# A change to a kernel

A Trainium2 kernel in Tile. Each change is traced through the code before it is run; then its result is given, and at the end why.

## The inputs

From the reference program:

~~~python
D_MODEL = 1024
BATCH = 1
SEQ = 256
DEPTH = 2
EPS = 1e-6
ROPE_THETA = 10000.0
NEG_INF = -1e30
D_FF = 2816
N_BRANCH = 3
MIX_WIDTH = 512
MLA_HEADS = 8
MLA_Q_RANK = 256
MLA_KV_RANK = 128
MLA_NOPE = 64
MLA_ROPE = 32
MLA_V = 64
MLA_QK = MLA_NOPE + MLA_ROPE
ATTN_BLOCK_Q = 128
GDN_HEADS = 4
GDN_DK = 128
GDN_DV = 128
GDN_CONV = 4
GDN_CHUNK = 64
MOBA_HEADS = 8
MOBA_DH = 64
MOBA_BLOCK = 256
MOBA_TOPK = 3
MOBA_QCHUNK = 64
IN_SPLITS = (
    MLA_Q_RANK,
    MLA_KV_RANK,
    MLA_ROPE,
    GDN_HEADS * GDN_DK,
    GDN_HEADS * GDN_DK,
    GDN_HEADS * GDN_DV,
    GDN_HEADS,
    GDN_HEADS,
    GDN_HEADS * GDN_DV,
    3 * MOBA_HEADS * MOBA_DH,
    N_BRANCH * D_MODEL,
)
D_IN = sum(IN_SPLITS)
SC_GROUPS = 8
SC_WIDTH = 512
SC_WIDTH_CONV = 3
CF_GROUPS = 8
CF_WIDTH = 512
CF_WIDTH_CONV = 31
EV_IN = 3 * SC_WIDTH + 2 * CF_WIDTH
EV_OUT_IN = SC_WIDTH + CF_WIDTH
LRU_HEADS = 8
LRU_WIDTH = 512
LRU_BLOCK = LRU_WIDTH // LRU_HEADS
LRU_CONV = 4
LRU_C = 8.0
def setup_inputs(seed=0):
    out = dict(first_inputs(seed))
    for name, value in second_inputs(seed + 1).items():
        if name != "x":
            out[name + "_2"] = value
    return out
def setup_inputs(seed=0):
    import zlib
    import numpy as np
    out = dict(_drawn_inputs(seed))
    spreads = {}
    factors = {'ffa_norm': 2.938,
     'mla_cq_norm': 8.0,
     'mla_ckv_norm': 8.0,
     'mla_q_norm': 8.0,
     'mla_k_norm': 8.0,
     'gdn_out_norm': 4.845,
     'moba_q_norm': 8.0,
     'moba_k_norm': 8.0,
     'ffb_norm': 3.761,
     'ev_cf_conv_b_2': 20.542,
     'ev_cf_ln_g_2': 21.388,
     'ev_cf_ln_b_2': 64.0,
     'od_lru_conv_b_2': 200.0,
     'od_lru_ba_2': 200.0,
     'od_lru_bx_2': 200.0,
     'od_q_norm_g_2': 143.672,
     'od_k_norm_g_2': 154.743,
     'ffn_conv_b_2': 64.0,
     'mix_norm_g_2': 2.86,
     'ffn_norm_g_2': 8.0,
     'od_lru_wa_2': 47.504,
     'od_lru_wx_2': 29.104,
     'od_lru_lam_2': 48.304,
     'od_lru_conv_w_2': 8.0}
    for name, (base, spread) in spreads.items():
        noise = np.random.default_rng([zlib.crc32(name.encode()), seed]).standard_normal(out[name].shape)
        drawn = base * np.exp(spread * noise) if base else spread * noise
        out[name] = jnp.asarray(drawn.astype(out[name].dtype))
    for name, factor in factors.items():
        out[name] = (out[name] * factor).astype(out[name].dtype)
    return out
~~~

## The kernel

This version passes the check below. Parts that the changes do not touch are left out, as marked.

~~~python
from contextlib import ExitStack
import numpy as np
import concourse.bass as bass
import concourse.tile as tile
from concourse import mybir
from concourse._compat import with_exitstack
F32 = mybir.dt.float32
F32R = mybir.dt.float32r
I32 = mybir.dt.int32
AF = mybir.ActivationFunctionType
OP = mybir.AluOpType
AX = mybir.AxisListType.X
S, D, DFF = 256, 1024, 2816
KD, KF = D // 128, DFF // 128
EPS = 1e-6
NEG = -1e30
MAGIC = float(0x5F3759DF)
DILS = ((128, 1), (512, 4), (2048, 16))
# ... lines 19 to 25 stand in the diff
    return [[(c, c + 256)] for c in starts]
_FF_IN = _mixed(*(o + c * 256 for c in range(11) for o in (0, DFF)))
_OUT = _runs((0, D))
def _rows(chunks, *kts):
    cuts = [(sum(kts[:i]), k) for i, k in enumerate(kts)]
    return [(c, cut) for c in chunks for cut in cuts]
STREAMS = {
    "ffa_w_in": _rows(_FF_IN, 8),
    "ffa_w_out": _rows(_OUT, *DOWN_KT),
    "w_in": _rows([[(0, 416), (1952, 1960)]] + [[(c, c + 512)] for c in range(2472, 4008, 512)], 4, 4)
            + _rows(_runs((416, 1952), (1960, 2472), (4008, 7080)), 8),
    "mla_w_uq": _rows([[(0, 768)]], 2),
    "mla_w_ukv": _rows([[(0, 1024)]], 1),
    "w_branch": [([(c, c + 512)], (4 * n, 4)) for n in range(3) for c in (0, 512)],
    "w_out": _rows(_OUT, 8),
    "ffb_w_in": _rows(_FF_IN, 8),
    "ffb_w_out": _rows(_OUT, *DOWN_KT),
    "ev_w_in_2": _rows(_runs((0, 2560)), 8),
    "ev_w_out_2": [(c, (k, 4)) for k in (0, 4) for c in _OUT],
    "od_w_in_2": _rows(_runs((0, 1024)), 8)
                 + [x for c in range(1024, 3328, 768)
                    for x in _rows([[(c, c + 512)]], 4, 4) + _rows(_runs((c + 512, c + 768)), 8)],
    "od_w_out_2": [(c, (k, n)) for k, n in ((0, 4), (4, 2)) for c in _OUT],
    "ffn_w_gate_2": _rows(_runs((0, DFF)), 8),
    "ffn_w_up_2": _rows(_runs((0, DFF)), 8),
    "ffn_w_down_2": _rows(_OUT, *DOWN_KT),
}
W_MOBA, W_GDN, W_Z, W_GATES = 2, 8, 14, 16
def _pack(w, chunks):
    layers, n = w.shape[0], w.shape[-1]
    w = w.reshape(layers, -1, 128, n)
    parts = []
    for l in range(layers):
        for pieces, (k0, kk) in chunks:
            v = np.concatenate([w[l, k0:k0 + kk, :, a:b] for a, b in pieces], axis=2)
            parts.append(v.transpose(1, 0, 2).reshape(-1))
    return np.concatenate(parts)
def _lay_out_params(inp):
    cols = []
    def chan(a):
        a = np.asarray(a).reshape(-1, 128)
        cols.append(a.T)
    def taps(a):
        k, c = a.shape
        cols.append(a.reshape(k, c // 128, 128).transpose(2, 1, 0).reshape(128, -1))
    def row(a):
        cols.append(np.broadcast_to(np.asarray(a).reshape(1, -1), (128, np.asarray(a).size)))
    def pad(a):
        c = np.zeros((128, 1), np.float32)
        c[:a.size, 0] = a
        cols.append(c)
    at = {}
    def put(name, f, a):
        at[name] = sum(c.shape[1] for c in cols)
        f(a)
    put("ffa_norm0", chan, inp["ffa_norm"][0])
    put("first", chan, inp["ffa_norm"][1])
    at["ffa_norm1"] = at["first"]
    for l in range(2):
        for nm in ("mix_norm", "ffb_norm", "mla_cq_norm", "mla_ckv_norm"):
            put(f"{nm}{l}", chan, inp[nm][l])
        for nm in ("mla_q_norm", "mla_k_norm"):
            put(f"{nm}{l}", pad, inp[nm][l])
            put(f"{nm}_rope{l}", row, inp[nm][l][64:96])
        for nm in ("moba_q_norm", "moba_k_norm", "gdn_a_log", "gdn_dt_bias"):
            put(f"{nm}{l}", row, inp[nm][l])
        put(f"gdn_conv{l}", taps, inp["gdn_conv"][l])
# ... lines 93 to 99 left out
    swapped = np.asarray(inp["ev_cf_conv_w_2"][0])[TAPS_HERE:TAPS_PE]
# ... lines 101 to 112 left out
def _constants():
# ... lines 114 to 116 left out
    def put(name, a):
        at[name] = sum(c.shape[1] for c in cols)
        cols.append(np.asarray(a, f).reshape(128, -1))
# ... lines 120 to 143 left out
def _all(gen):
    while True:
        try:
            next(gen)
        except StopIteration as e:
            return e.value
def _mix(main, fill, ratio):
    due = 0.0
    while True:
# ... lines 153 to 157 left out
        while due >= 1:
            due -= 1
            next(fill, None)
def _weave(*gens):
    gens = list(gens)
    while gens:
# ... lines 164 to 170 left out
def _chain(*gens):
    for g in gens:
        for _ in g:
            yield
class _Net:
# ... lines 176 to 180 left out
        ps = bass.MemoryType.PSUM
# ... lines 182 to 197 left out
    def ps(self, name="pm"):
# ... lines 199 to 201 left out
    def chunk(self, name, i, between=None):
        nc = self.nc
        if (name, i) in self.early:
            return self.early.pop((name, i))
        chunks = [(kt, sum(b - a for a, b in cols)) for cols, (_, kt) in STREAMS[name]]
        sizes = [128 * kt * cols for kt, cols in chunks]
        layer, j = divmod(i, len(chunks))
        off = layer * sum(sizes) + sum(sizes[:j])
# ... lines 210 to 216 left out
        step = WPIECE // cols
        for k0 in range(0, kt, step):
            kk = min(step, kt - k0)
            m = kk * cols
            if between is not None:
                between(k0)
                nc.sync.dma_start(out=st[:, k0 * cols:k0 * cols + m], in_=src(k0 * cols, m))
            s = st[:, k0 * cols:k0 * cols + m]
            hi = self.whl.tile([128, WPIECE], F32R, tag="whi", name="whi")
            lo = self.whl.tile([128, WPIECE], F32R, tag="wlo", name="wlo")
            self.hi = nc.scalar.activation(hi[:, :m], s, AF.Copy).ins
            nc.vector.tensor_tensor(lo[:, :m], s, hi[:, :m].bitcast(F32), op=OP.subtract)
            v = lambda t: t[:, :m].rearrange("p (k c) -> p k c", k=kk)
            pieces.append((k0, kk, v(hi), v(lo)))
        return pieces
    def lazy(self, name, i):
        nc = self.nc
        chunks = [(kt, sum(b - a for a, b in cols)) for cols, (_, kt) in STREAMS[name]]
        off = sum(128 * kt * cols for kt, cols in chunks[:i])
        kt, cols = chunks[i]
        step = WPIECE // cols
        got = []
        def load():
            got.append(self.wst.tile([128, WMAX], F32, tag="st", name="st"))
            nc.sync.dma_start(out=got[0][:, :kt * cols], in_=bass.AP(
                tensor=self.w[name].tensor, offset=off, ap=[[kt * cols, 128], [1, kt * cols]]))
        def part(k0):
            def high():
                kk = min(step, kt - k0)
                m = kk * cols
                src = got[0][:, k0 * cols:k0 * cols + m]
                hi = self.whl.tile([128, WPIECE], F32R, tag="whi", name="whi")
                lo = self.whl.tile([128, WPIECE], F32R, tag="wlo", name="wlo")
                nc.scalar.activation(hi[:, :m], src, AF.Copy)
                v = lambda t: t[:, :m].rearrange("p (k c) -> p k c", k=kk)
                def low():
                    nc.vector.tensor_tensor(lo[:, :m], src, hi[:, :m].bitcast(F32), op=OP.subtract)
                return (k0, kk, v(hi), v(lo)), low
            return high
        return load, [part(k0) for k0 in range(0, kt, step)]
# ... lines 257 to 261 left out
    def train(self, calls):
        last = None
        for out, a, b, kw in calls:
            if last is None:
                last = self.nc.tensor.matmul(out, a, b, **kw).ins
            else:
                with self.tc.issue_after(last):
                    last = self.nc.tensor.matmul(out, a, b, **kw).ins
    def split(self, hi, lo, src, scale=None):
        nc = self.nc
        if scale is None:
            nc.scalar.activation(hi, src, AF.Copy)
            nc.vector.tensor_tensor(lo, src, hi.bitcast(F32), op=OP.subtract)
        else:
            nc.scalar.activation(hi, src, AF.Copy, scale=scale)
            nc.vector.scalar_tensor_tensor(lo, src, scale, hi.bitcast(F32), op0=OP.mult, op1=OP.subtract)
    def rsqrt(self, v, n, name="rs"):
# ... lines 279 to 284 left out
        for _ in range(3):
# ... lines 286 to 305 left out
    def rows(self, cols, name):
# ... lines 307 to 333 left out
    def stats(self, row=True):
# ... lines 335 to 344 left out
        if row:
            self.R = self.rows(self.rc, "R")
    def xs(self, k):
        return self.xh[:, k, :], self.xl[:, k, :]
    def gather_T(self, p, xs, pieces, first, last, col=0, blocks=2):
        for k0, kk, hi, lo in pieces:
            for b in range(blocks):
                c = slice(col + b * 128, col + (b + 1) * 128)
                for k in range(kk):
                    self.mm3(p[:, b * S:(b + 1) * S], (hi[:, k, c], lo[:, k, c]), xs(k0 + k),
                             first == k0 + k and b == 0, last == k0 + k, skip_group_check=True)
                yield
    def gather_pair(self, ps, xx, pieces, first, last):
        mm = self.nc.tensor.matmul
        for k0, kk, hi, lo in pieces:
            for b, p in enumerate(ps):
                c = slice(b * 128, (b + 1) * 128)
                for k in range(kk):
                    x = xx[:, k0 + k - first]
                    mm(p, hi[:, k, c], x.rearrange("p e s -> p (e s)"), start=first == k0 + k, stop=False,
                       skip_group_check=True)
                    mm(p[:, S:], lo[:, k, c], x[:, 0, :], start=False, stop=last == k0 + k, skip_group_check=True)
    def proj_pair(self, name, i, get, nm):
        ps = [get(nm) for _ in range(2)]
        self.gather_pair(ps, self.xx, self.chunk(name, i), 0, KD - 1)
        return ps
    def gather_nat(self, p, xs, pieces, first, last, cols):
        for k0, kk, hi, lo in pieces:
            for t in range(2):
                for k in range(kk):
                    x = [a[:, t * 128:(t + 1) * 128] for a in xs(k0 + k)]
                    self.mm3(p[:, t * cols:(t + 1) * cols], x, (hi[:, k, :], lo[:, k, :]),
                             first == k0 + k and t == 0, last == k0 + k, skip_group_check=True)
                yield
    def proj_T(self, name, i, nm="pp"):
        p = self.pa(nm)
        yield from self.gather_T(p, self.xs, self.chunk(name, i), 0, KD - 1)
        return p
    def proj_nat(self, name, i, cols, nm="pn"):
        p = self.pa(nm)
        yield from self.gather_nat(p, self.xs, self.chunk(name, i), 0, KD - 1, cols)
        return p
    def wide_nat(self, name, i, cols, nm="pn"):
        ps = [self.pa(nm) for _ in range(2)]
        for j in range(2):
            for k0, kk, hi, lo in self.chunk(name, i + j):
                for t in range(2):
                    for k in range(kk):
                        m = 4 * j + k0 + k
                        x = [a[:, t * 128:(t + 1) * 128] for a in self.xs(m)]
                        self.mm3(ps[t][:, :cols], x, (hi[:, k, :], lo[:, k, :]), m == 0, m == KD - 1)
# ... lines 396 to 399 left out
    def residual(self, gain, name, layer, kts, xs, scale=None):
# ... lines 401 to 403 left out
        for c in range(4):
            pair = not callable(xs) and c < 3
            p = [self.pa("pr") for _ in range(2)] if pair else self.pa("pr")
            k0 = 0
            for j, kk in enumerate(kts):
                pieces = self.chunk(name, (layer * 4 + c) * len(kts) + j)
                if pair:
                    self.gather_pair(p, xs, pieces, -k0, sum(kts) - 1 - k0)
                else:
                    parts = xs if callable(xs) else lambda k: (xs[:, k, 0, :], xs[:, k, 1, :])
                    _all(self.gather_T(p, lambda k: parts(k0 + k), pieces, -k0, sum(kts) - 1 - k0))
                k0 += kk
# ... lines 416 to 439 left out
    def start(self, gain, weights):
# ... lines 441 to 446 left out
        first = self.pat["first"]
        dma(out=self.P[:, :first], in_=self.params[:, :first])
# ... lines 449 to 451 left out
        first_hi = self.hi
        self.early[weights[1]] = self.chunk(*weights[1])
        dma(out=self.C, in_=self.consts[:, :self.cat["dil0"]])
        dma(out=self.P[:, first:], in_=self.params[:, first:])
# ... lines 456 to 461 left out
    def ffn(self, gate, up, down, layer, scale, gain, conv=None):
        nc = self.nc
        v2 = lambda a: a.rearrange("p (b s) -> p b s", b=2)
        with ExitStack() as ctx:
            big = ctx.enter_context(self.tc.tile_pool(name="ffg", bufs=1))
            wk = ctx.enter_context(self.tc.tile_pool(name="ffw", bufs=2))
# ... lines 468 to 476 left out
            for c in range(11):
# ... lines 478 to 480 left out
                else:
                    pg = _all(self.proj_T(*gate(c), "pg"))
                if c == 0:
                    pu = _all(self.proj_T(*up(c), "pu"))
# ... lines 485 to 515 left out
    def attend_p(self, at, T, sc, nsc):
        nc = self.nc
        L = [self.ps("pL") for _ in T]
# ... lines 519 to 523 left out
        for e in range(2):
# ... lines 525 to 540 left out
            prs.append(pr)
        return prs
    def attend_o(self, at, prs, vs, po):
        nc = self.nc
        PT = []
        for pr in prs:
# ... lines 547 to 549 left out
            PT.append(at.tile([128, 384], F32, tag="PT", bufs=2, name="PT"))
# ... lines 551 to 580 left out
    def rope(self, at, x, heads, d, tabs, t):
# ... lines 582 to 584 left out
        m1, m2 = (self.work(at, heads * d).rearrange("p (h d) -> p h d", h=heads) for _ in range(2))
# ... lines 586 to 589 left out
    def rope_tables(self, pool, gain, d, name):
        out = []
        for nm in ("cos", "sin"):
# ... lines 593 to 595 left out
            out.append(t)
        return out
    def mixer(self, l, gain):
        pool = lambda ctx, name, bufs, **kw: ctx.enter_context(
            self.tc.tile_pool(name=name, bufs=bufs, reuse_waits="tile", **kw))
        with ExitStack() as ctx:
# ... lines 602 to 606 left out
            with ExitStack() as c2:
# ... lines 608 to 621 left out
                with ExitStack() as c3:
# ... lines 623 to 630 left out
                    _all(m)
# ... lines 632 to 643 left out
                _all(f2)
            with ExitStack() as c2:
# ... lines 646 to 651 left out
                us = tiles("us")
# ... lines 653 to 660 left out
                with self.tc.manual_schedule(engines={mybir.EngineType.PE}):
                    with ExitStack() as c3:
# ... lines 663 to 665 left out
                        _all(side)
                        _mix(self.gdn_solve(out, us, M), rest, 1.65)
                    cr.close()
                    with ExitStack() as c3:
                        brs[1] = _mix(self.gdn_scan(big, pool(c3, "mxj", 2), scal, out, us, got["sz"], vq), rest, 1.5)
                    _all(rest)
            with ExitStack() as c2:
# ... lines 673 to 675 left out
                _all(self.merge(l, big, mg, 1, got["gate1"], brs[1], (mh, ml)))
                self.residual(gain, "w_out", l, (8,), lambda k: (mh[:, k, :], ml[:, k, :]))
    def gates(self, l, big, out, n, c):
# ... lines 679 to 685 left out
        out.append(th)
    def merge(self, l, big, mg, n, gate, br, last=None):
        nc = self.nc
        for c in range(2):
            pieces = self.chunk("w_branch", 6 * l + 2 * n + c)
            ps = [self.pa("pb") for _ in range(2)]
            for piece in pieces:
                for b in range(2):
                    _all(self.gather_T(ps[b], lambda k: (br[0][:, k, :], br[1][:, k, :]), [piece], 0, 3, col=256 * b))
                    yield
            for b in range(2):
# ... lines 697 to 704 left out
                (nc.gpsimd if last is None else nc.vector).tensor_tensor(v, v, g, op=OP.add)
                if last is not None:
                    self.split(last[0][:, m:m + 2, :], last[1][:, m:m + 2, :], v, 0.5)
    def branch_out(self, big):
        return [big.tile([128, 4, S], F32R, tag=f"br{e}", bufs=2, name=f"br{e}") for e in "hl"]
    def mla_c(self, l, big):
        nc = self.nc
        csb = big.tile([128, 2, 424], F32, name="csb")
        ps = _all(self.wide_nat("w_in", 28 * l, 424, "pc"))
# ... lines 714 to 719 left out
    def mla_qkv(self, l, at, tmp, csb, q, kn, kv):
# ... lines 721 to 731 left out
        for _ in range(3):
# ... lines 733 to 752 left out
        ps = [[self.ps("pq") for h in range(2)] for t in range(2)]
        for k0, kk, hi, lo in self.chunk("mla_w_uq", l):
            for t in range(2):
                for h in range(2):
                    c = slice(h * 384, (h + 1) * 384)
                    self.mm3(ps[t][h][:, :384], cs(k0, t), (hi[:, 0, c], lo[:, 0, c]), k0 == 0, k0 == 1)
# ... lines 759 to 860 left out
    def gdn_gates(self, l, gp, csb):
# ... lines 862 to 876 left out
        for _ in range(2):
# ... lines 878 to 930 left out
    def gdn_keys(self, gk, at, raw, Dn, beta):
# ... lines 932 to 935 left out
        for t in range(2):
            p = self.transposes("pgk", lambda h: raw[:, h, t * 128:(t + 1) * 128])
            kr.append(gk.tile([128, 512], F32, name=f"kr{t}"))
# ... lines 939 to 950 left out
        for t in range(2):
            p = self.ps("pA")
            self.inner(p, raw, raw, t)
            A.append(gk.tile([128, 256], F32, name=f"A{t}"))
# ... lines 955 to 972 left out
    def gdn_rest(self, out, wk, raw, scal, Dt, kr, rs, vq):
# ... lines 974 to 998 left out
        for t in range(2):
# ... lines 1000 to 1002 left out
            qd.append(wk.tile([128, 512], F32, name=f"qd{t}"))
# ... lines 1004 to 1066 left out
    def gdn_solve(self, out, us, M):
# ... lines 1068 to 1070 left out
        for t in range(2):
            pw = [self.ps("pw") for _ in range(2)]
# ... lines 1073 to 1084 left out
            nc.scalar.activation(us[t], p, AF.Copy)
            yield
    def gdn_scan(self, big, wk, scal, out, us, sz, vq):
# ... lines 1088 to 1113 left out
        for c in range(4):
# ... lines 1115 to 1119 left out
            if c > 0:
# ... lines 1121 to 1124 left out
                nc.vector.tensor_tensor(vn[wr, :], us[t][wr, :], po[wr, :], op=OP.subtract)
                yield
            else:
                vn = us[t]
# ... lines 1129 to 1141 left out
                cc = slice(h * 128, (h + 1) * 128)
                mm(po[orow, cc], qkT[t][wr, h * 64:h * 64 + 64], vn[wr, cc],
                   start=(c == 0 and h == 0), stop=True, skip_group_check=True)
            nc.scalar.activation(on[orow, :], po[orow, :], AF.Copy)
            yield
            if c == 1:
                ons = [norm(0, on)]
            if c == 2:
                yield
                finish(0, ons[0])
        r = norm(1, on)
        for _ in range(4):
            yield
        finish(1, r)
        yield
        return oh, ol
    def gdn_z(self, l, big, wk):
        nc = self.nc
        sz = big.tile([128, 4, S], F32, name="sz")
        g = self.par(f"gdn_out_norm{l}", 1)
        for c in range(2):
            p = yield from self.proj_T("w_in", 28 * l + W_Z + c, "pz")
            v = sz[:, 2 * c:2 * c + 2, :]
            nc.vector.tensor_tensor(v, p.rearrange("p (b s) -> p b s", b=2), self.Rb(), op=OP.mult)
            th = wk.tile([128, 2, S], F32, tag="gth", name="zt")
            nc.scalar.activation(th, v, AF.Tanh, scale=0.5)
            nc.vector.scalar_tensor_tensor(v, th, 1.0, v, op0=OP.add, op1=OP.mult)
            nc.vector.tensor_scalar(v, v, g, 0.5, op0=OP.mult, op1=OP.mult)
        return sz
    def diagonals(self, pool):
        nc = self.nc
        n, here, there = 4 * TAPS, TAPS_HERE, TAPS_PE - TAPS_HERE
        self.cw = pool.tile([128, n], F32, name="cw")
        nc.scalar.activation(self.cw, self.par("cf_conv", n), AF.Copy, scale=0.5)
        cs = pool.tile([128, 4 * there], F32, name="cws")
        nc.scalar.activation(cs, self.par("cf_swap", 4 * there), AF.Copy, scale=0.5)
        eye = pool.tile([128, 64], F32, name="eye2")
        half = lambda c: slice(64 * c, 64 * c + 64)
        for c in range(2):
            nc.gpsimd.tensor_copy(eye[half(c), :], self.ident[half(c), half(c)])
        self.dg = pool.tile([128, 4, TAPS_PE, 64], F32, name="dg")
        for b in range(4):
            for k0, m, w in ((0, here, self.cw[:, TAPS * b:TAPS * b + here]), (here, there, cs[:, there * b:there * (b + 1)])):
                nc.gpsimd.tensor_tensor(self.dg[:, b, k0:k0 + m, :], eye.unsqueeze(1).to_broadcast([128, m, 64]),
                                        w.unsqueeze(2).to_broadcast([128, m, 64]), op=OP.mult)
    def even(self, gain):
        nc = self.nc
        v2 = lambda a: a.rearrange("p (b s) -> p b s", b=2)
        half = lambda c: slice(64 * c, 64 * c + 64)
        ET = mybir.EngineType
        with ExitStack() as ctx:
            big = ctx.enter_context(self.tc.tile_pool(name="evb", bufs=1))
            wk = ctx.enter_context(self.tc.tile_pool(name="evw", bufs=2))
            ctx.enter_context(self.tc.manual_schedule(engines={ET.PE, ET.DVE, ET.Activation}))
            yh = big.tile([128, 8, S], F32R, name="yh")
            yl = big.tile([128, 8, S], F32R, name="yl")
            ys = lambda k: (yh[:, k, :], yl[:, k, :])
            u, us = (big.tile([128, 4, S + TAPS - 1], F32, name=n) for n in ("u", "us"))
            nc.gpsimd.memset(u[:, :, 0:TAPS - 1], 0.0)
            cv = big.tile([128, 4, S], F32, name="cv")
            sq = big.tile([128, 4, S], F32, name="sq")
            RR = big.tile([128, S], F32, name="RR")
            hn = big.tile([128, 8], F32, name="hn")
            CW = lambda b, k: self.cw[:, TAPS * b + k:TAPS * b + k + 1]
            T2 = lambda n: wk.tile([128, 2, S], F32, tag=n, name=n)
            tt, stt = nc.vector.tensor_tensor, nc.vector.scalar_tensor_tensor
# ... lines 1208 to 1214 stand in the diff
                    spent[0] -= cost
                    part()
                if not todo:
                    spent[0] = 0.0
            names = [("ev_w_in_2", i) for i in (6, 8, 7, 9, 2, 4, 0, 3, 5, 1)] + [("ev_w_out_2", i) for i in range(8)]
            stream = []
            for name, i in names:
                load, parts = self.lazy(name, i)
                stream += [(load if k == 0 else None, part) for k, part in enumerate(parts)]
            ready = []
            at = [0]
            def high():
                if at[0] < len(stream):
                    load, part = stream[at[0]]
                    at[0] += 1
                    if load:
                        load()
                    piece, low = part()
                    ready.append(piece)
                    return low
                return lambda: None
            def step(p, xs, first, last, us=1.6):
                _all(self.gather_T(p, xs, [ready.pop(0)], first, last))
                low = high()
                pump(us)
                low()
            def proj(nm):
                p = got[nm] = self.pa("p" + nm[0])
                return [lambda: step(p, self.xs, 0, KD - 1)] * 2
            def row():
                self.R = self.rows(self.rc, "R")
            def gate(c):
                def z():
                    got["z"] = T2("z")
                    tt(got["z"], v2(got[f"g{c}"]), self.Rb(), op=OP.mult)
                    nc.scalar.activation(got["z"], got["z"], AF.Tanh, scale=0.5)
                def a():
                    got["ua"] = T2("ua")
                    tt(got["ua"], v2(got[f"a{c}"]), self.Rb(), op=OP.mult)
                def out():
                    b = slice(2 * c, 2 * c + 2)
                    stt(u[:, b, TAPS - 1:], got["z"], 1.0, got["ua"], op0=OP.add, op1=OP.mult)
                    for e in range(2):
                        nc.scalar.dma_start(out=us[half(e), b, :], in_=u[half(1 - e), b, :])
                    for m in (2 * c, 2 * c + 1):
                        nc.scalar.activation(cv[:, m, :], u[:, m, TAPS - 1:], AF.Identity, scale=CW(m, TAPS - 1),
                                             bias=self.par("cf_b", 1, m))
                return (0.6, z), (0.6, a), (0.6, out)
            def taps(c):
                def tap(m, k):
                    return lambda: stt(cv[:, m, :], u[:, m, k:k + S], CW(m, k), cv[:, m, :], op0=OP.mult, op1=OP.add)
                return [(0.4, tap(m, k)) for k in range(TAPS_PE, TAPS - 1) for m in (2 * c, 2 * c + 1)]
            def train(b):
                if b % 2 == 0:
                    got["pcv", b] = [self.ps("pcv") for _ in range(2)]
                ps, e = got["pcv", b - b % 2], b % 2
                for i in range(TAPS_HERE):
                    for x, k in ((0, i), (1, TAPS_HERE + i)):
                        for r in range(2):
# ... lines 1274 to 1280 stand in the diff
                return [(0.6, one(r)) for r in range(2)]
            def scaled(c):
                def part():
                    got["t1"] = T2("t1")
                    tt(got["t1"], v2(got[f"c{c}"]), self.Rb(R=RR), op=OP.mult)
                return 0.6, part
            def short(c):
                def cx():
                    got["cx"] = wk.tile([128, 2, S + 2], F32, tag="cx", name="cx")
                    nc.gpsimd.memset(got["cx"][:, :, 0:2], 0.0)
                    tt(got["cx"][:, :, 2:], v2(got[f"x{c}"]), got["t1"], op=OP.mult)
                    got["cs"] = T2("cs")
                    for b in range(2):
                        nc.scalar.activation(got["cs"][:, b, :], got["cx"][:, b, 2:], AF.Copy,
                                             scale=self.par("sc_conv", 1, 3 * (2 * c + b) + 2))
                def tap(b, k):
                    def part():
                        o = got["cs"][:, b, :]
                        stt(o, got["cx"][:, b, k:k + S], self.par("sc_conv", 1, 3 * (2 * c + b) + k), o, op0=OP.mult, op1=OP.add)
                        if (b, k) == (1, 0):
                            nc.gpsimd.tensor_tensor(got["cs"], got["cs"], self.Rb(), op=OP.mult)
                    return part
                return [(0.6, cx)] + [(0.4, tap(b, k)) for k in (1, 0) for b in range(2)]
            def gated(c):
                def y():
                    got["y"] = T2("y")
                    tt(got["y"], v2(got[f"b{c}"]), got["cs"], op=OP.mult)
                    nc.scalar.activation(yh[:, 2 * c:2 * c + 2, :], got["y"], AF.Copy)
                def low():
                    tt(yl[:, 2 * c:2 * c + 2, :], got["y"], yh[:, 2 * c:2 * c + 2, :].bitcast(F32), op=OP.subtract)
                return (0.6, y), (0.6, low)
            def mean():
                pm = self.ps("pmean")
                for k in range(4):
                    nc.tensor.matmul(pm[:, :S], self.ones, cv[:, k, :], start=(k == 0), stop=(k == 3))
                def less():
                    m = wk.tile([128, S], F32, tag="mean", name="mean")
# ... lines 1318 to 1324 stand in the diff
                    for k in range(4):
                        nc.tensor.matmul(p[:, t:t + 1], sq[:, k, t * 128:(t + 1) * 128], self.ones[:, 0:1],
                                         start=(k == 0), stop=(k == 3))
                def root():
# ... lines 1329 to 1335 stand in the diff
                    nc.tensor.matmul(p[:, t * 128:(t + 1) * 128], got["r"][:, t:t + 1].to_broadcast([128, 128]),
                                     self.ident, start=True, stop=True)
                def copy():
                    got["RL"] = self.nrm.tile([128, S], F32, tag="R", bufs=2, name="RL")
                    nc.vector.tensor_copy(got["RL"], p[:, :S])
                def norm(b):
                    def part():
                        vv = cv[:, b:b + 2, :]
                        tt(vv, vv, self.Rb(R=got["RL"]), op=OP.mult)
                        th = got["th", b] = T2("th")
                        for e in range(2):
                            nc.scalar.activation(th[:, e, :], cv[:, b + e, :], AF.Tanh, scale=hn[:, b + e:b + e + 1],
                                                 bias=hn[:, 4 + b + e:5 + b + e])
                        for m in (b, b + 1):
                            nc.vector.tensor_scalar(cv[:, m, :], cv[:, m, :], self.par("ln_g", 1, m),
                                                    self.par("ln_b", 1, m), op0=OP.mult, op1=OP.add)
                    return part
                def out(b):
                    def part():
                        th = got["th", b]
                        stt(th, th, 1.0, cv[:, b:b + 2, :], op0=OP.add, op1=OP.mult)
                        nc.scalar.activation(yh[:, 4 + b:6 + b, :], th, AF.Copy, scale=0.5)
                        stt(yl[:, 4 + b:6 + b, :], th, 0.5, yh[:, 4 + b:6 + b, :].bitcast(F32), op0=OP.mult, op1=OP.subtract)
                    return part
                add((0.4, copy), (1.4, norm(0)), (1.4, norm(2)), (1.4, out(0)), (1.4, out(2)))
            lows = [high() for _ in range(2)]
            for low in lows:
                low()
            nc.vector.tensor_scalar(hn, self.par("ln_g", 8), 0.5, None, op0=OP.mult)
            a0, a1 = proj("a0")
            a0()
            self.stats(row=False)
            a1()
            row()
            g0, g1 = proj("g0")
            g0()
            add(gate(0)[1], (0.4, lambda: tt(RR, self.R, self.R, op=OP.mult)))
            g1()
            add(gate(0)[0], gate(0)[2])
            a0, a1 = proj("a1")
            a0()
            add(*taps(0))
            a1()
            g0, g1 = proj("g1")
            g0()
            train(0)
            todo.insert(0, gate(1)[1])
            g1()
            todo.insert(0, gate(1)[0])
            train(1)
            todo.insert(0, gate(1)[2])
            c0, c1 = proj("c0")
            c0()
            add(*join(0), *taps(1))
            c1()
            todo.insert(0, scaled(0))
            x0, x1 = proj("x0")
            x0()
            x1()
            todo[:0] = short(0)
            train(2)
            b0, b1 = proj("b0")
            b0()
            b1()
            todo[:0] = gated(0)
            train(3)
            add(*join(1))
# ... lines 1403 to 1428 stand in the diff
                    self.update(gain, c - 1, ps[c - 1])
            self.update(gain, 3, ps[3])
    def odd(self, gain):
        nc = self.nc
        v2 = lambda a: a.rearrange("p (b s) -> p b s", b=2)
        with ExitStack() as ctx:
            big = ctx.enter_context(self.tc.tile_pool(name="odb", bufs=1))
            wk = ctx.enter_context(self.tc.tile_pool(name="odw", bufs=2))
            yh = big.tile([128, 6, S], F32R, name="yh")
            yl = big.tile([128, 6, S], F32R, name="yl")
            wa, wx = (big.tile([128, 4, 128], F32, name=nm) for nm in ("wa", "wx"))
            for w, src in ((wa, self.lru[0]), (wx, self.lru[1])):
                nc.gpsimd.memset(w, 0.0)
                for e in range(2):
                    nc.scalar.dma_start(out=w[64 * e:64 * e + 64, :, 64 * e:64 * e + 64],
                                        in_=src[0, e::2].rearrange("h i j -> i h j"))
            dil = big.tile([128, 1152], F32, name="dil")
            nc.scalar.dma_start(out=dil, in_=self.consts[:, self.cat["dil0"]:])
            xc = big.tile([128, 4, S], F32, name="xc")
            hs = big.tile([128, 4, S], F32, name="lh")
            qT, kT, q, k, v = (big.tile([128, 3, 2, S], F32, name=nm) for nm in ("qT", "kT", "q", "k", "v"))
            gqk = big.tile([128, 1], F32, name="gqk")
            nc.vector.scalar_tensor_tensor(gqk, self.par("od_q_norm_g_2", 1), 0.125, self.par("od_k_norm_g_2", 1),
                                           op0=OP.mult, op1=OP.mult)
            ys = lambda k: (yh[:, k, :], yl[:, k, :])
            def lru_x():
                ps = []
                for c in range(2):
                    ps.append((yield from self.proj_T("od_w_in_2", c, "plx")))
                self.stats()
                return ps
            def lru_conv(c, p):
                z = wk.tile([128, 2, S + 3], F32, tag="lz", name="lz")
                nc.gpsimd.memset(z[:, :, 0:3], 0.0)
                nc.vector.tensor_tensor(z[:, :, 3:], v2(p), self.Rb(), op=OP.mult)
                W = lambda m, k: self.par("lru_conv", 1, 4 * m + k)
                for b in range(2):
                    m = 2 * c + b
                    nc.scalar.activation(xc[:, m, :], z[:, b, 3:], AF.Identity, scale=W(m, 3),
                                         bias=self.par("lru_conv_b", 1, m))
                for k in (2, 1, 0):
                    for b in range(2):
                        m = 2 * c + b
                        nc.vector.scalar_tensor_tensor(xc[:, m, :], z[:, b, k:k + S], W(m, k), xc[:, m, :],
                                                       op0=OP.mult, op1=OP.add)
                yield
            def qkv(i, z):
                ss = self.tiny.tile([128, 24], F32, tag="ss24", bufs=2, name="ssd")
                for g in range(3):
                    if g == 0:
                        ps = yield from self.wide_nat("od_w_in_2", 4 + 3 * i, 512, "pd")
                        for t in range(2):
                            nc.scalar.activation(z[:, 0:2, t, :], v2(ps[t]), AF.Copy, scale=self.rc[:, t:t + 1])
                    elif g == 2:
                        p = yield from self.proj_nat("od_w_in_2", 6 + 3 * i, 256, "pd")
                        self.nat_heads(z[:, g], p, 256)
                    if i == 2:
                        continue
                    junk = wk.tile([128, 512], F32, tag="junk", name="junk")
                    nc.scalar.activation(junk, z[:, g].rearrange("p t c -> p (t c)"), AF.Square)
                    nc.vector.reduce_sum(ss[:, 8 * g:8 * g + 8], junk.rearrange("p (a d) -> p a d", d=64), axis=AX)
                if i == 2:
                    return
                nc.vector.tensor_scalar(ss, ss, 1.0 / 64, EPS, op0=OP.mult, op1=OP.add)
                r = self.rsqrt(ss, 24, "rd")
                for g in range(3):
# ... lines 1495 to 1523 left out
            def lru_out():
                for c in range(2):
                    ps.append(self.pa("pr"))
                    yield from self.gather_T(ps[c], ys, self.chunk("od_w_out_2", c), 0, 5)
            px = _all(lru_x())
# ... lines 1529 to 1532 left out
            _all(turned)
            _all(core)
            turned = turn(1, k, kT)
            _mix(lru_gate(), turned, 0.5)
            _all(turned)
# ... lines 1538 to 1540 left out
            _all(fill)
            self.norm_begin(gain)
            for c in range(4):
                if c > 1:
                    ps.append(self.pa("pr"))
                    _all(self.gather_T(ps[c], ys, self.chunk("od_w_out_2", c), 0, 5))
                _all(self.gather_T(ps[c], lambda k: ys(4 + k), self.chunk("od_w_out_2", 4 + c), -4, 1))
                self.update(gain, c, ps[c])
    def dil_attn(self, wk, dil, qT, kT, v, yh, yl, PTs, values):
        nc = self.nc
        spans = (slice(0, 384), slice(384, 1152))
        rows = [slice(64 * e, 64 * e + 64) for e in range(2)]
        def first(j, out):
            T = lambda nm: self.tiny.tile([128, 4], F32, tag=f"d{nm}", name=f"d{nm}")
            pr = [wk.tile([128, 1152], F32, tag="dpr", bufs=4, name="dpr") for _ in range(2)]
            mx, sm = [T("mx") for _ in range(2)], [T("sm") for _ in range(2)]
            for i, (gs, t, n) in enumerate((((0, 1, 2), 0, 128), ((0, 1), 1, 256), ((2,), 1, 256))):
                L = [self.ps(f"pdL{i}") for _ in range(2)]
                self.train([(L[e][:, a * n:(a + 1) * n], qT[rows[e], g, j, t * 128:(t + 1) * 128],
                             kT[rows[e], g, j, 0:n], dict(start=True, stop=True))
# ... lines 1561 to 1576 left out
            out.append(pr)
        prs = []
        yield from first(0, prs)
        for j in range(2):
            if j == 0:
                yield from first(1, prs)
            PT = {}
# ... lines 1584 to 1591 left out
            _all(values)
            po = self.ps("pdo")
            self.train([(po[rows[e], q], v[:, g, t, (2 * j + e) * 64:(2 * j + e + 1) * 64], PT[g, e][:, c],
# ... lines 1595 to 1703 left out
~~~

## The check

Each version is built for the chip and then run in the instruction-level simulator with its race detector on. The run must end, and the outputs must be finite and agree with the reference within bounds. A version can fail by a data race, a semaphore race, a deadlock, NaN or inf, wrong values, a read of memory that it has not written, or a refusal by the build. The simulator fills memory that was never written with NaN and refuses most reads of bytes that still belong to an earlier tile. Tile gives a tile its slot at its first write; tiles of one tag take their slots in the order in which the code first writes them, while other ready work may be reordered; a deadlock over slots is found when the kernel is built. The race detector takes semaphore waits and drains, with what follows from them, as order. Queue order serves between TensorE's matmuls and transposes, except in the row-tile case below; on another engine it does not order a compute instruction's write after an earlier compute instruction's read, whatever the distance. It also counts as data races, when nothing orders them, two engines on one PSUM bank and 32-partition quadrant, reads included; two matmuls from different row tiles of one tiling mode into one bank and quadrant; and two Pool instructions in which different Q7 cores both read or both write the same 16 partitions, the cores being counted from each operand's start partition. A wait on an engine's compute instruction covers its earlier compute instructions. Most reads of SBUF or PSUM bytes last written under another tensor's name are refused, padding included.

## Change 1, to the kernel above

~~~diff
--- before.py
+++ after.py
@@ -19,7 +19,7 @@
 DOWN_KT = (8, 7, 7)
 WMAX = 2048
 WPIECE = 1024
-TAPS, TAPS_HERE, TAPS_PE = 31, 10, 20
+TAPS, TAPS_HERE, TAPS_PE = 31, 9, 18
 def _runs(*spans):
     return [[(c, c + 256)] for a, b in spans for c in range(a, b, 256)]
 def _mixed(*starts):
@@ -1208,7 +1208,12 @@
             todo, got, spent = [], {}, [0.0]
             def add(*parts):
                 todo.extend(parts)
+            def drain():
+                print("DRAIN", len(todo))
+                while todo:
+                    pump(todo[0][0])
             def pump(us):
+                print("pump", us, round(spent[0],2), len(todo), round(sum(c for c,_ in todo),2))
                 spent[0] += us
                 while todo and spent[0] >= 0.5 * todo[0][0]:
                     cost, part = todo.pop(0)
@@ -1274,7 +1279,7 @@
                             nc.tensor.matmul(ps[r][half(r ^ x), e * S:(e + 1) * S], self.dg[half(r), b, k, :],
                                              (us if x else u)[half(r), b, k:k + S], start=(i == 0),
                                              stop=(i == TAPS_HERE - 1), skip_group_check=True)
-                pump(4.0)
+                pump(3.6)
             def join(c):
                 def one(r):
                     return lambda: tt(cv[:, 2 * c:2 * c + 2, :], cv[:, 2 * c:2 * c + 2, :], v2(got["pcv", 2 * c][r]), op=OP.add)
@@ -1318,7 +1323,7 @@
                     nc.scalar.activation(m, pm[:, :S], AF.Copy, scale=1.0 / 512)
                     tt(cv, cv, m.unsqueeze(1).to_broadcast([128, 4, S]), op=OP.subtract)
                     nc.scalar.activation(sq, cv, AF.Square)
-                add((1.2, less))
+                todo.insert(0, (1.2, less))
             def var():
                 p = self.ps("pvar")
                 for t in range(2):
@@ -1329,7 +1334,7 @@
                     v = self.tiny.tile([128, 2], F32, tag="vms", name="vln")
                     nc.vector.tensor_scalar(v, p[:, 0:2], 1.0 / 512, EPS, op0=OP.mult, op1=OP.add)
                     got["r"] = self.rsqrt(v, 2, "rln")
-                add((2.4, root))
+                todo.insert(0, (2.4, root))
             def scale_rows():
                 p = self.ps("prow")
                 for t in range(2):
@@ -1403,26 +1408,25 @@
             c0, c1 = proj("c1")
             c0()
             c1()
-            todo.insert(0, scaled(1))
+            todo.append(scaled(1))
+            drain()
+            mean()
             x0, x1 = proj("x1")
             x0()
+            var()
             x1()
-            add(*short(1))
+            todo[:0] = short(1)
             b0, b1 = proj("b1")
             b0()
-            mean()
+            scale_rows()
             b1()
             todo[:0] = gated(1)
-            pump(2.0)
-            var()
             self.norm_begin(gain)
             ps = []
             for c in range(4):
                 ps.append(self.pa("pr"))
                 step(ps[c], ys, 0, 7)
-                if c == 1:
-                    scale_rows()
-            pump(9.0)
+            drain()
             for c in range(4):
                 step(ps[c], lambda k: ys(4 + k), -4, 3, 0.0)
                 if c > 0:
~~~

### Trace

1. Hunks in order.
 - Constants: `TAPS_HERE, TAPS_PE` go from 10, 20 to 9, 18. This touches `dg`, `cws`, the `cf_swap` columns, the trips of `train`, and the range of `taps`.
 - `drain()` is new, and `pump` gains a print. Both act at trace time.
 - `train` pumps 3.6 instead of 4.0.
 - `less` and `root` go to the front of `todo` instead of the back.
 - Tail: `scaled(1)` is appended and drained. `mean()` moves before x1, `var()` between its halves, and `scale_rows()` between the halves of b1. `short(1)` goes to the front. `pump(2.0)` after `gated(1)` is removed, and `pump(9.0)` becomes `drain()`. These touch `cv`, `sq`, `yh`, `yl`, the PSUM tiles of `pa`/`ps`, and `got`.

2. Do the tap counts still cover 31 taps? `train` runs `for i in range(TAPS_HERE)` with k = i and k = 9 + i, so it covers 0..8 and 9..17. `taps` runs `range(TAPS_PE, TAPS - 1)`, which is 18..29, and `gate.out` applies tap 30 through `CW(m, TAPS - 1)`. That is 18 + 12 + 1 = 31, each once. `dg` is [128, 4, 18, 64]. It is filled at k 0..8 from `self.cw[:, TAPS * b:TAPS * b + 9]` and at 9..17 from `cs[:, 9*b:9*(b+1)]`. `cs` has 36 columns, and `swapped` is cut by `[TAPS_HERE:TAPS_PE]`, 9 rows. The lines that place it among the parameters are left out. The visible lengths agree, and `dg` shrinks by 2 * 4 * 64 * 4 = 2048 bytes per partition.

3. PSUM flags in `train`: `start=(i == 0)` and `stop=(i == TAPS_HERE - 1)` follow the constant. For fixed r, both x values read rows `half(r)` and write `ps[r]`, so each bank is written by one row tile only. The Trainium skill, PSUM page, makes unordered writes from different row tiles of one tiling mode into one bank and quadrant a collision; that pairing is absent here.

4. `pump` and the work queue up to the tail, by hand. With an empty list, `spent` is reset to 0.
 - g1 of c=0 empties gate(0).a and RR. The next step empties z and out.
 - taps(0) adds 24 parts. a1 pops 4, g0 pops 4, `train(0)` with 3.6 pops 9, and 7 remain.
 - gate(1).a goes in front. g1 pops it and about 3 taps. z goes in front, and `train(1)` pops z and the last 4. gate(1).out goes in front, and c0 pops it.
 - join(0) and taps(1) add 26 parts. c1 pops both joins and one tap. scaled(0) goes in front, x0 pops it and 2 taps, and x1 pops 4, so 17 are left.
 - short(0) goes in front. `train(2)` pops all five and 4 taps, leaving 13. b0 and b1 take 4 each, leaving 5. gated(0) goes in front, and `train(3)` empties the list.
 - join(1) is then added, and the first half of proj c1 pops both.
 The rounding of a comparison at 0.2 moves a tap by one place, not a dependency. Does any part read `got` too early? `train(2)` reads u block 2, written by gate(1).out in the c0 step before it. This closes.

5. Can `drain()` spin? `pump(todo[0][0])` adds the cost of the front part, and a part is popped once `spent` reaches half that cost. A negative `spent` is made up by further trips. It terminates. After the first drain, `scaled(1)` has run against the complete c1 PSUM tile, and `spent` is 0.

6. `mean()` directly after that drain: are the `cv` values final? Both parts of join(1) and all of taps(1) are already emitted, as counted in step 4, so `nc.tensor.matmul(pm[:, :S], self.ones, cv[:, k, :], ...)` follows every `cv` write. The list is [less]. x0 does `pump(1.6)`: 1.6 >= 0.6, so `less` runs and writes `sq` by `nc.scalar.activation(sq, cv, AF.Square)`. `var()` then reads `sq`, written under that name. Its `root` costs 2.4, and x1 gives 1.6 >= 1.2, so `got["r"]` exists before `scale_rows()`.

7. `todo[:0] = short(1)` has costs 0.6, 0.4, 0.4, 0.4, 0.4. b0 pumps 1.6: cx leaves 1.0, then three taps leave about -0.2. One tap remains, (b, k) = (1, 0). `scale_rows()` uses `got["r"]` and adds copy, norm(0), norm(2), out(0), out(2) behind it. b1 pumps to 1.4: the tap leaves 1.0, copy leaves 0.6, and norm(0) needs 0.7. The list is [norm(0), norm(2), out(0), out(2)]. `got["cs"]` is complete, including its Pool multiply.

8. `todo[:0] = gated(1)` makes the list [y, low, norm(0), norm(2), out(0), out(2)]. The next line is `self.norm_begin(gain)`, whose body is left out; `todo` is local to `even` and is not passed to it. Does anything run `y` and `low` before their output is read? The old `pump(2.0)` stood exactly here and popped both. It is gone.

9. First trip of the output loop, c = 0: `step(ps[c], ys, 0, 7)`. The first line of `step` is `_all(self.gather_T(p, xs, [ready.pop(0)], first, last))`; `pump(us)` comes only after it. Which k does the piece cover? `ev_w_out_2` is `[(c, (k, 4)) for k in (0, 4) for c in _OUT]`, so kt = 4 and cols = 256. `step = WPIECE // cols` is 4, so there is one piece with k0 = 0 and kk = 4. `gather_T` calls `xs(k0 + k)` for k = 0..3, that is yh[:, 0..3, :] and yl[:, 0..3, :].

10. Who wrote those? gated(0) wrote `yh[:, 0:2, :]` and `yl[:, 0:2, :]`. Blocks 2 and 3 are written only by gated(1), through `nc.scalar.activation(yh[:, 2 * c:2 * c + 2, :], got["y"], AF.Copy)` and the subtraction into `yl`. Those parts are still in `todo`. `pump(1.6)` of this same step pops them, after the matmuls have been traced. Tile derives dependencies from traced accesses, so it can only hold the later writes behind these reads; PE is also under `manual_schedule`. Blocks 2 and 3 of `yh`/`yl` are therefore read with no earlier write under their names.

11. Could the tile's allocation save this? `yh` has its slot since gated(0), so building need not fail. The bytes of blocks 2 and 3 are either NaN fill or bytes of a tile from an earlier pool, and both are reads the simulator refuses. No schedule puts the write first.

12. Remaining places. After the c = 0 gather, `y` and `low` are popped (1.6 with the 0.6 carried gives 2.2, then 1.0), and norm(0) runs. The c = 1..3 gathers then see blocks 0..3 written. The final `drain()` empties norm and out before `ys(4 + k)` is read with `step(..., 0.0)`, so blocks 4..7 are in place. The PSUM slot count of `pa` is in left-out lines; the b1 tile is read by `y`, emitted right after the first output gather, and nothing printed shows a cycle.

13. Weighing: the tap constants, `drain`, and the moved mean, variance and row scaling all close. One fault stands, certain on every schedule: the first output projection step reads yh/yl blocks 2 and 3 before gated(1) is traced. The forecast is a refused read of unwritten or foreign bytes at that matmul, ahead of any NaN or wrong value at the output.

Verdict before the run: it reads memory that it has not written, or goes out of bounds (chance of passing: 3 in 100).

### Result

The version read memory that it had not written, or went out of bounds.

~~~text
RuntimeError: Attempt to read data for sbuf tensor yh_15058 (id: 1931) accessed memory that's potentially conflicting with
  - gx_13244 (line 469, 
~~~

## Trying a fix

Steps 8 to 10 found this. The refused `yh_15058` is `even`'s `yh`; the conflicting `gx_13244`, line 469, is an earlier tile, and the message is cut there. A repair must trace `gated(1)` before the first output `step`; the removed `pump(2.0)` does so.

~~~diff
--- before.py
+++ after.py
@@ -1422,4 +1422,5 @@
             b1()
             todo[:0] = gated(1)
+            pump(2.0)
             self.norm_begin(gain)
             ps = []
~~~

With 0.6 carried, `pump(2.0)` starts from 2.6: `y` leaves 2.0, `low` 1.4 and `norm(0)` about 0. Blocks 2 and 3 of `yh` and `yl` then precede their first reader. The later steps and `drain()` write blocks 4 to 7 before their gathers. No tile or PSUM request is added. The remaining risk is a hidden fault in the moved `mean`, `var` and `scale_rows`, or in the left-out `cf_swap` layout; the recount shows none. Chance of passing: 88 in 100.

The patched version passed the check.

The pass, in the simulator and not on a chip, confirms the fault and shows none in the rest of the change, whose hunks no run tested alone. The patch cures it and gives up only the removal of `pump(2.0)`, which also traces `norm(0)` early. The forecast's "The later steps and `drain()` write blocks 4 to 7" is false: the steps for c = 1 and 2 do, and `drain()` finds an empty queue. Both debug prints remain to be removed.

## Why change 1 failed

The check's rule decides: most reads of bytes still under an earlier tile's name are refused, and this matmul's read is one of them. Tile can order only accesses already traced, so a write traced later is held behind the read. Before the change, `pump(2.0)` stood between `todo[:0] = gated(1)` and the first gather and protected these lines. A chip would be harmed too: by the code's order the first output chunk of 256 columns would multiply stale SBUF data, with no error (not run).

The trace in hindsight. Steps 8 to 10 decided it. One detail of step 12 is false: the final `drain()` finds an empty queue, because the pumps of c = 1, 2 and 3 have already run norm(2), out(0) and out(2). Its conclusion that blocks 4..7 are in place still holds. Step 7 is off by one tap: in floating point 0.6 - 0.4 falls just short of 0.2, so b0 runs two taps and leaves two; b1 runs both and still ends with 0.6 and the same four parts. Of the other recounts these hold: 9 + 9 + 12 + 1 = 31 taps, `dg` smaller by 2048 bytes, 24 taps reduced to 7 by `train(0)`, and a queue of six parts with 0.6 carried before the output loop. Step 11 left NaN fill or older bytes open; the message settles it as the bytes of `gx`. Step 2 on the parameter placement, step 8 on `norm_begin` and step 12 on the `pa` slots rested on left-out lines. The patched version keeps 9 and 18 and the moved mean and variance, so no fault shows there in the simulator.

To carry over. When a change moves or removes a pump of a trace-time work queue, list what is still queued at each later read and check whether the consuming helper traces its reads before it pumps.
